# A change to a kernel

A Trainium2 kernel in raw Bass. Each change is traced through the code before it is run; then its result is given, and at the end why.

## The inputs

From the reference program:

~~~python
D_MODEL = 1024
BATCH = 1
SEQ = 1024
DEPTH = 1
CHUNK = 64
D_MIX = D_MODEL
GLA_W = D_MIX // 2
GLA_HEADS = 4
GLA_DV = GLA_W // GLA_HEADS
GLA_DK = GLA_DV // 2
GLA_QK_W = GLA_HEADS * GLA_DK
GLA_GATE_RANK = 16
GLA_GATE_TAU = 16.0
HGRN_W = D_MIX // 4
HGRN_HEADS = 4
HGRN_DV = HGRN_W // HGRN_HEADS
HGRN_DK = 64
HGRN_QK_W = HGRN_HEADS * HGRN_DK
SB_W = D_MIX - GLA_W - HGRN_W
SB_HEADS = 4
SB_DH = SB_W // SB_HEADS
SB_BLOCK = 128
IN_WIDTHS = (GLA_QK_W, GLA_QK_W, GLA_W, GLA_GATE_RANK, GLA_W,
             HGRN_QK_W, HGRN_QK_W, HGRN_W, HGRN_W,
             SB_W, SB_W, SB_W, SB_W)
D_IN = sum(IN_WIDTHS)
EPS = 1e-6
ROPE_THETA = 500000.0
Q_BLOCK = 128
A_HEADS = 8
A_KV_HEADS = 2
A_HEAD_DIM = 64
A_ROT_DIM = A_HEAD_DIM // 4
IDX_HEADS = 8
IDX_DIM = 64
IDX_ROT_DIM = IDX_DIM // 4
INDEX_TOPK_MAX = 256
B_HEADS = 8
B_Q_RANK = 256
B_KV_RANK = 128
B_NOPE_DIM = 64
B_ROPE_DIM = 32
B_V_DIM = 64
D_FF = 2816
CONV_WIDTH = 3
A_Q_W = A_HEADS * A_HEAD_DIM
def setup_inputs(seed=0):
    out = dict(first_inputs(seed))
    for name, value in second_inputs(seed + 1).items():
        if name != "x":
            out[name + "_2"] = value
    return out
def setup_inputs(seed=0):
    import zlib
    import numpy as np
    out = dict(_drawn_inputs(seed))
    spreads = {}
    factors = {'b_ada': 2.772,
     'b_gla_gate': 5.941,
     'gla_norm_w': 2.953,
     'hgrn_norm_w': 3.839,
     'norm_mix_g_2': 6.475,
     'idx_k_norm_g_2': 8.0,
     'q_a_norm_g_2': 8.0,
     'kv_a_norm_g_2': 8.0,
     'norm_ffn_g_2': 3.757,
     'conv_b_2': 7.852,
     'norm_final_g_2': 2.847}
    for name, (base, spread) in spreads.items():
        noise = np.random.default_rng([zlib.crc32(name.encode()), seed]).standard_normal(out[name].shape)
        drawn = base * np.exp(spread * noise) if base else spread * noise
        out[name] = __import__('jax').numpy.asarray(drawn.astype(out[name].dtype))
    for name, factor in factors.items():
        out[name] = (out[name] * factor).astype(out[name].dtype)
    return out
~~~

## The kernel

This version passes the check below. Parts that the changes do not touch are left out, as marked.

~~~python
import math
import numpy as np
import concourse.bass as bass
from concourse import mybir
F32 = mybir.dt.float32
U32 = mybir.dt.uint32
I32 = mybir.dt.int32
ALU = mybir.AluOpType
ACT = mybir.ActivationFunctionType
AX = mybir.AxisListType
P = 128
T = 1024
NT = T // P
# ... lines 14 to 17 left out
MASKED = -1e30
# ... lines 19 to 27 left out
TOPK = 256
# ... lines 29 to 33 left out
        self.sem, self.n = k.sem(name), 0
    def mark(self, ins):
        ins.then_inc(self.sem, 1)
        self.n += 1
        return self.n
class Weights:
# ... lines 40 to 52 left out
        _, blocks, width = self.chunks[n]
        return self.slot[n % self.RING][:, 0:blocks * width].rearrange("p (k n) -> p k n", n=width)
    def load(self, sp, n):
# ... lines 56 to 58 left out
        for at, src, width in self.chunks[n][0]:
            sp.dma_start(v[:, :, at:at + width], src.rearrange("(k p) n -> p k n", p=P)).then_inc(self.landed[i], 16)
# ... lines 61 to 71 left out
    def sem(self, name):
        self.own.append(self.nc.alloc_semaphore(name=name))
        return self.own[-1]
# ... lines 75 to 77 left out
        for sem in self.cleared:
            self.nc.release_semaphore(sem)
        for sem in self.own:
            self.nc.gpsimd.sem_clear(sem)
        self.own, self.cleared = [], self.own
def plan(nc, k):
# ... lines 84 to 91 left out
    k.small = place("small", [P, 256], 5)
# ... lines 93 to 123 left out
class NormTranspose:
    def __init__(self, nc, k, name, x, scratch, out=None):
        self.nc, self.k, self.x, self.scratch, self.bank0 = nc, k, x, scratch, 0
        self.out = x if out is None else out
        self.squares = k.small[:, 0:8]
        self.rms = k.small[:, 8:16]
        self.rstd = k.small[:, 16:24]
        self.root = k.small[:, 24:32]
# ... lines 132 to 134 left out
    def act_stats(self, act, ready):
        for i in range(NT):
            ready(act, i)
            self.nc.scalar.activation(self.scratch[:, i, :], self.x[:, i, :], ACT.Square,
                                      accum_out=self.squares[:, i:i + 1]).then_inc(self.summed, 1)
# ... lines 140 to 172 left out
def stage_input(nc, k):
# ... lines 174 to 178 left out
    ccol, cact, bcol = k.small[:, 32:40], k.small[:, 40:48], k.small[:, 48:64]
# ... lines 180 to 188 left out
    with nc.Block() as block:
        @block.sync
        def _(sp):
            for h in range(2):
                sp.dma_start(x[:, 4 * h:4 * h + 4, :], xd[4 * h:4 * h + 4].rearrange("i p d -> p i d")).then_inc(x_in[h], 16)
            for n in range(4):
                sp.dma_start(ada[:, n, :, :], wd[:, n * 512:(n + 1) * 512].rearrange("(k p) n -> p k n", p=P)).then_inc(ada_in[n], 16)
            k.w.load_up_to(sp, 0)
            for n in range(4, 6):
                sp.dma_start(ada[:, n, :, :], wd[:, n * 512:(n + 1) * 512].rearrange("(k p) n -> p k n", p=P)).then_inc(ada_in[n], 16)
            k.w.load_up_to(sp, 1)
        @block.gpsimd
        def _(pool):
# ... lines 202 to 208 left out
            pool.affine_select(out=k.strict[:, :], in_=k.strict[:, :], compare_op=ALU.is_gt, fill=0.0, base=0,
                               pattern=[[-1, P]], channel_multiplier=1).then_inc(built, 1)
            for l in range(7):
# ... lines 212 to 217 left out
                pool.affine_select(out=v, in_=v, compare_op=ALU.is_ge, fill=0.0, base=0,
# ... lines 219 to 221 left out
                pool.affine_select(out=v, in_=v, compare_op=ALU.is_ge, fill=0.0, base=h - 1,
                                   pattern=[[2 * h, nb], [0, h]], channel_multiplier=-1).then_inc(built, 1)
        @block.scalar
        def _(act):
            act.dma_start(ccol, k.c.rearrange("o (k p) -> p (o k)", p=P), allow_slow_non_contiguous=True).then_inc(vec_in, 16)
            act.dma_start(bcol, k.b_ada[0, 0:2 * D].rearrange("(k p) -> p k", p=P), allow_slow_non_contiguous=True).then_inc(vec_in, 16)
            act.dma_start(gate_bias[:, :], k.b_ada[0, 2 * D:3 * D].partition_broadcast(P)).then_inc(vec_in, 16)
            norm.act_stats(act, lambda e, i: e.wait_ge(x_in[i // 4], 16))
            act.wait_ge(vec_in, 48)
            nc.scalar.activation(cact, ccol, ACT.Silu).then_inc(silu_done, 1)
            norm.store(act, 0)
            act.wait_ge(cols_done, 2)
            act.wait_ge(norm.by_dve, NT)
            act.wait_ge(norm.by_act, NT)
            for b in range(0, KB, 2):
                nc.scalar.activation(k.hT[:, b, :], k.hT[:, b, :], ACT.Identity, bias=k.shiftcol[:, b:b + 1],
                                     scale=k.scalecol[:, b:b + 1]).then_inc(hmod, 1)
# ... lines 239 to 279 left out
class Projection:
    def __init__(self, nc, k, name, jobs, banks=8, src=None):
        self.nc, self.k, self.jobs, self.nb, self.src = nc, k, jobs, banks, src
        self.done = k.sem(f"{name}_product")
# ... lines 284 to 286 left out
        for job in jobs:
            count[job["by"]] += 1
            self.nth.append(count[job["by"]])
            k.w.freed[job["chunk"]] = (self.done, len(self.nth))
# ... lines 291 to 293 left out
    def pe_jobs(self, pe, lo, hi):
        k, w = self.k, self.k.w
        src = self.src if self.src is not None else k.hT
        for j in range(lo, hi):
            job = self.jobs[j]
            if j == 0 or self.jobs[j - 1]["chunk"] != job["chunk"]:
                w.wait(pe, job["chunk"])
# ... lines 301 to 303 left out
            wv = w.view(job["chunk"])
            for b in range(KB):
                if job["kind"] == "tokens":
                    i, c0, width = job["tile"], job["col"], job["width"]
                    ins = self.nc.tensor.matmul(self.bank(j)[:, 0:width], src[:, b, i * P:(i + 1) * P],
                                                wv[:, b, c0:c0 + width], start=(b == 0), stop=(b == KB - 1))
                else:
                    c, h = job["col"], job["half"]
                    ins = self.nc.tensor.matmul(self.bank(j), wv[:, b, c:c + P], src[:, b, h * 512:(h + 1) * 512],
                                                start=(b == 0), stop=(b == KB - 1))
            ins.then_inc(self.done, 1)
# ... lines 315 to 320 left out
def store_act(nc, out, src, how):
# ... lines 322 to 327 left out
    return nc.scalar.activation(out, src, ACT.Copy, scale=float(how))
def store_dve(nc, out, src, how):
    if how == "copy":
        return nc.vector.tensor_copy(out, src)
    return nc.vector.tensor_scalar(out, src, float(how), None, ALU.mult)
def job_out(job):
    if job["kind"] == "tokens":
        return job["dest"](job["tile"])
    return job["dest"][:, job["half"] * 512:(job["half"] + 1) * 512]
def run_stores(nc, proj, eng, who):
    for j, job in enumerate(proj.jobs):
        if job["by"] != who:
            continue
        width = job["width"] if job["kind"] == "tokens" else 512
        eng.wait_ge(proj.done, j + 1)
        store = store_act if who == "act" else store_dve
        store(nc, job_out(job), proj.bank(j)[:, 0:width], job["how"]).then_inc(proj.stored[who], 1)
# ... lines 345 to 358 left out
def softplus_act(nc, act, m, chain, ready):
# ... lines 360 to 362 left out
    n = chain.mark(nc.scalar.activation(m.t1[:, :, :], m.t1[:, :, :], ACT.Exp, scale=-1.0))
    act.wait_ge(chain.sem, n)
    return chain.mark(nc.scalar.activation(m.t1[:, :, :], m.t1[:, :, :], ACT.Ln, bias=1.0))
# ... lines 366 to 369 left out
def stage_gla_projection(nc, k):
# ... lines 371 to 375 left out
    bias = k.small[:, 64:66]
    jobs = []
# ... lines 378 to 383 left out
    proj = Projection(nc, k, "gla_proj", jobs, banks=6)
# ... lines 385 to 387 left out
    with nc.Block() as block:
        @block.sync
        def _(sp):
            k.w.load_up_to(sp, k.c_qfb + 1)
        @block.gpsimd
        def _(pool):
            n = Steps(k, "pool_step2")
            c = n.mark(pool.memset(m.keep[:, :], 1.0))
            pool.wait_ge(n.sem, c)
            pool.memset(m.keep[:, :].rearrange("p (i t) -> p i t", t=P)[:, :, 0:1], 0.0).then_inc(d.sem, 1)
        d.n += 1
        @block.scalar
        def _(act):
            act.dma_start(lra_w[:, :, :], k.w_in[0][:, LRA:GA].rearrange("(k p) n -> p k n", p=P)).then_inc(vec_in, 16)
            act.dma_start(gate2[:, :], k.w_gla_gate2[0]).then_inc(vec_in, 16)
            act.dma_start(bias, k.b_gla_gate[0].rearrange("(k p) -> p k", p=P), allow_slow_non_contiguous=True).then_inc(vec_in, 16)
            act.dma_start(m.gain[:, :], k.gla_norm_w[0].partition_broadcast(P)).then_inc(vec_in, 16)
            for h in range(2):
                act.wait_ge(lra_mm, h + 1)
                nc.scalar.activation(lraT[:, h * 512:(h + 1) * 512], k.banks[0:RANK, 6 + h, :], ACT.Copy).then_inc(lra_st, 1)
            run_stores(nc, proj, act, "act")
            softplus_act(nc, act, m, a, lambda e: e.wait_ge(z_st, 4))
# ... lines 410 to 428 left out
        def _(dve):
            def negated(g):
                for h in range(2):
                    dve.wait_ge(z_mm, 2 * g + h + 1)
                    nc.vector.tensor_scalar(m.t0[:, g, h * 512:(h + 1) * 512], k.banks[:, 6 + h, :], bias[:, g:g + 1], -1.0,
# ... lines 434 to 447 left out
def run_stores_range(nc, proj, eng, who, lo, hi):
    for j in range(lo, hi):
        job = proj.jobs[j]
        if job["by"] != who:
            continue
        width = job["width"] if job["kind"] == "tokens" else 512
        eng.wait_ge(proj.done, j + 1)
        store = store_act if who == "act" else store_dve
        store(nc, job_out(job), proj.bank(j)[:, 0:width], job["how"]).then_inc(proj.stored[who], 1)
def stage_hgrn_projection(nc, k):
    m = k.hgrn = Mixer(k, "hgrn", 64)
    lg, ex, tot, pr, lb, om = (k.small[:, c:c + 2] for c in (66, 68, 70, 72, 74, 76))
    jobs = []
# ... lines 461 to 466 left out
    proj = Projection(nc, k, "hgrn_proj", jobs)
    vec_in = k.sem("hgrn_vec_in")
    a, d = Steps(k, "hgrn_act"), Steps(k, "hgrn_dve")
    with nc.Block() as block:
        @block.sync
        def _(sp):
            k.w.load_up_to(sp, k.c_qkc + 1)
        @block.scalar
        def _(act):
# ... lines 476 to 479 left out
            a.mark(nc.scalar.activation(m.kT[:, :, :], m.t2[:, :, :], ACT.Sigmoid, scale=-1.0))
# ... lines 481 to 484 left out
            a.mark(nc.scalar.activation(m.t1[:, :, :], m.t1[:, :, :], ACT.Exp, scale=-1.0))
            act.wait_ge(a.sem, 4)
            a.mark(nc.scalar.activation(m.t1[:, :, :], m.t1[:, :, :], ACT.Ln, bias=1.0))
            act.wait_ge(a.sem, 5)
            a.mark(nc.scalar.activation(m.t0[:, :, :], m.t2[:, :, :], ACT.Exp, scale=-1.0))
# ... lines 490 to 493 left out
        def _(pe):
            proj.pe_jobs(pe, 0, len(jobs))
        @block.vector
        def _(dve):
            run_stores_range(nc, proj, dve, "dve", 0, 8)
            dve.wait_ge(vec_in, 32)
            d.mark(nc.vector.tensor_tensor(tot, lg, lg, ALU.subtract))
# ... lines 501 to 505 left out
            d.mark(nc.vector.tensor_tensor(lb, pr, pr, ALU.subtract))
# ... lines 507 to 509 left out
            for g in range(2):
                d.mark(nc.vector.tensor_scalar(m.t0[:, g, :], m.t0[:, g, :], 3e38, lb[:, g:g + 1], ALU.min, ALU.mult))
# ... lines 512 to 515 left out
            n = d.mark(nc.vector.scalar_tensor_tensor(out=m.t1[:, :, :], in0=m.t2[:, :, :], scalar=0.0, in1=m.t1[:, :, :],
                                                      op0=ALU.min, op1=ALU.subtract))
# ... lines 518 to 523 left out
def stage_gated_attention(nc, k, m, first_block):
# ... lines 525 to 528 left out
    S = p(f"{nm}_scores", [P, 2, NT, P], 176)
# ... lines 530 to 535 left out
    dec = k.small[:, 80:88]
    ssq, ms, root, rstd = (k.small[:, c:c + 16] for c in (96, 112, 128, 144))
# ... lines 538 to 554 left out
    with nc.Block() as block:
# ... lines 556 to 682 left out
        def _(dve):
            for g in range(2):
# ... lines 685 to 687 left out
                nc.vector.tensor_tensor(ke[:, :].rearrange("p (i t) -> p i t", t=P),
                                        b3[:, :, P - 1:P].to_broadcast([P, NT, P]), b3, ALU.subtract).then_inc(pre, 1)
                def differences(l):
# ... lines 691 to 696 left out
                    nc.vector.tensor_tensor(e[:, :, 0, :], mid, b4[:, :, 0, :], ALU.subtract).then_inc(diff, 1)
                    nc.vector.tensor_tensor(e[:, :, 1, :], b4[:, :, 1, :], mid, ALU.subtract).then_inc(diff, 1)
                differences(0)
                differences(1)
                nc.vector.memset(ST[:, 0, :], 0.0).then_inc(pre, 1) if g == 0 else nc.vector.memset(k.small[:, 79:80], 0.0).then_inc(pre, 1)
                dve.wait_ge(eb, 3 * g + 3)
                nc.vector.tensor_copy(k.small[:, 88:96], dec).then_inc(pre, 1)
                for st in range(8):
                    s = 8 * g + st
                    base = 4 if s % 2 == 0 else 0
                    for half in range(2):
                        for hh in range(2):
# ... lines 709 to 717 left out
                            else:
                                dve.wait_ge(picked, n - 3)
                                mask = k.levels[:, st - 1, :].bitcast(U32).unsqueeze(1).to_broadcast([P, 4, P])
                                nc.vector.copy_predicated(dst, mask, src).then_inc(picked, 1)
                    if st == 0:
# ... lines 723 to 726 left out
                        for i in range(NT - 1):
# ... lines 728 to 731 left out
                            else:
                                dve.wait_ge(rec, n0 + i)
                                nc.vector.scalar_tensor_tensor(out=ST[:, i + 1, :], in0=ST[:, i, :],
                                                               scalar=k.small[:, 88 + i:89 + i], in1=u,
                                                               op0=ALU.mult, op1=ALU.add).then_inc(rec, 1)
                        nc.vector.memset(k.small[:, 78:79], 0.0).then_inc(rec, 1)
# ... lines 738 to 754 left out
    jobs = []
# ... lines 756 to 762 left out
    proj = Projection(nc, k, "stick_proj", jobs)
    with nc.Block() as block:
        @block.sync
        def _(sp):
            k.w.load_up_to(sp, k.c_out[1])
        @block.scalar
        def _(act):
            run_stores(nc, proj, act, "act")
        @block.tensor
        def _(pe):
            proj.pe_jobs(pe, 0, len(jobs))
        @block.vector
        def _(dve):
            run_stores(nc, proj, dve, "dve")
def stage_stick_attention(nc, k):
    p = k.place
    A = p("sb_softplus", [P, 2, T], 136)
    B = p("sb_weight", [P, 2, T], 144)
# ... lines 781 to 799 left out
    with nc.Block() as block:
        @block.sync
        def _(sp):
            sp.dma_start(k.xres[:, :, :], k.x[0].rearrange("(i p) d -> p i d", p=P)).then_inc(x_in, 16)
        @block.scalar
        def _(act):
            def exponentials(n):
# ... lines 807 to 810 left out
                nc.scalar.activation(A[:, n % 2, 0:w], z(n), ACT.Exp, scale=sc).then_inc(e_done, 1)
                act.wait_ge(capped, n + 1)
                nc.scalar.activation(A[:, n % 2, 0:w], A[:, n % 2, 0:w], ACT.Ln, bias=1.0).then_inc(l_done, 1)
            exponentials(0)
            for n in range(N):
# ... lines 816 to 819 left out
                nc.scalar.activation(B[:, n % 2, 0:w], B[:, n % 2, 0:w], ACT.Exp).then_inc(w_done, 1)
# ... lines 821 to 827 left out
        def _(pe):
# ... lines 829 to 840 left out
            for n, (i, h) in enumerate(items):
# ... lines 842 to 844 left out
                for j in range(i + 1):
# ... lines 846 to 849 left out
                    ins = nc.tensor.transpose(k.banks[:, 4 + j // 4, (j % 4) * P:(j % 4 + 1) * P],
                                              B[:, n % 2, j * P:(j + 1) * P], k.ident[:, :])
# ... lines 852 to 865 left out
        def _(dve):
            c0 = d.mark(nc.vector.tensor_scalar(neg[:, :], k.strict[:, :], 1.0, -MASKED, ALU.subtract, ALU.mult))
# ... lines 868 to 885 left out
            for n, (i, h) in enumerate(items):
# ... lines 887 to 889 left out
                a, b = A[:, n % 2, 0:w], B[:, n % 2, 0:w]
# ... lines 891 to 899 left out
                c = d.mark(nc.vector.scalar_tensor_tensor(out=b, in0=z(n), scalar=sc, in1=b, op0=ALU.mult, op1=ALU.subtract))
# ... lines 901 to 905 left out
def stage_first_output(nc, k):
# ... lines 907 to 910 left out
    mixg = k.small[:, 160:168]
    sq1, ms1, rt1, rs1 = (k.small[:, c:c + 8] for c in (168, 176, 184, 192))
    jobs = [dict(chunk=k.c_out[h], kind="tokens", tile=i, col=0, width=512, by="dve", dest=h, how="gate")
            for i in range(NT) for h in range(2)]
    proj = Projection(nc, k, "first_out", jobs, banks=6, src=k.oT)
# ... lines 916 to 921 left out
    with nc.Block() as block:
        @block.sync
        def _(sp):
            sp.wait_ge(x1_done, NT)
            sp.dma_start(k.x1_dram.rearrange("(i p) d -> p i d", p=P), x[:, :, :]).then_inc(x1_out, 16)
            k.w.load_up_to(sp, k.c_akv)
            sp.wait_ge(x1_out, 16)
        @block.gpsimd
        def _(pool):
            pool.wait_ge(k.x_again, 16)
            for j, job in enumerate(jobs):
                i, h = job["tile"], job["dest"]
                pool.wait_ge(proj.stored["dve"], j + 1)
                xs = x[:, i, h * 512:(h + 1) * 512]
                pool.tensor_tensor(xs, xs, tmp[:, j % 2, :], ALU.add).then_inc(added, 1)
        @block.scalar
        def _(act):
            act.dma_start(fnw[:, :], k.final_norm_w.partition_broadcast(P)).then_inc(vec_in, 16)
            act.dma_start(mixg, k.norm_mix_g_2[0].rearrange("(k p) -> p k", p=P), allow_slow_non_contiguous=True).then_inc(vec_in, 16)
            for i in range(NT):
                act.wait_ge(added, 2 * i + 2)
                nc.scalar.activation(k.hT[:, i, :], x[:, i, :], ACT.Square, accum_out=sq1[:, i:i + 1]).then_inc(summed, 1)
            act.wait_ge(d.sem, 1)
            a.mark(nc.scalar.activation(rt1, ms1, ACT.Sqrt))
            act.wait_ge(summed, NT)
            norm.act_stats(act, lambda e, i: e.wait_ge(x1_done, i + 1))
            norm.store(act, 0)
        @block.tensor
        def _(pe):
            proj.pe_jobs(pe, 0, len(jobs))
            pe.wait_ge(proj.stored["dve"], len(jobs))
            norm.pe_transpose(pe)
        @block.vector
        def _(dve):
            for j, job in enumerate(jobs):
                dve.wait_ge(proj.done, j + 1)
                if j >= 2:
                    dve.wait_ge(added, j - 1)
                h = job["dest"]
# ... lines 961 to 979 left out
def rope_dve(nc, dve, d, x1, x2, cos, sin, t):
    V = nc.vector
# ... lines 982 to 986 left out
    d.mark(V.tensor_tensor(x1, t[0], t[1], ALU.subtract))
    return d.mark(V.tensor_tensor(x2, t[2], t[3], ALU.add))
def stage_second_projection(nc, k):
# ... lines 990 to 1002 left out
    sm = k.small
    k.posq, k.iw = p("pos_col", [P, NT], 7), p("iw", [P, NT, 8], 7.0625)
    posi = sm[:, 200:208].bitcast(I32)
# ... lines 1006 to 1011 left out
    jobs = token_jobs(k.c_aq, 0, 512, lambda i: aq[:, i, :], 64 ** -0.5)
# ... lines 1013 to 1015 left out
    proj = Projection(nc, k, "second_proj", jobs)
# ... lines 1017 to 1022 left out
    C2 = float(np.float32(np.round((2 * math.pi - C1) * 2 ** 20) / 2 ** 20))
    C3 = float(np.float32(2 * math.pi - C1 - C2))
    MAGIC = 1.5 * 2 ** 23
    freq = [float(THETA ** (-np.float32(2 * j) / np.float32(16))) for j in range(8)]
    freq += [float(THETA ** (-np.float32(2 * j) / np.float32(32))) for j in range(16)]
    with nc.Block() as block:
        @block.sync
        def _(sp):
            k.w.load_up_to(sp, k.c_gate[1])
        @block.gpsimd
        def _(pool):
            for f, v in enumerate(freq):
                pool.memset(inv[:, f:f + 1], v).then_inc(pl.sem, 1)
            pool.wait_ge(ready, 1)
            pool.tensor_copy(ik2[:, :, :].rearrange("p i (two f) -> p i two f", two=2),
                             mix[:, :, 0:64].unsqueeze(2).to_broadcast([P, NT, 2, 64])).then_inc(copies, 1)
            pool.wait_ge(ready, 2)
            for g in range(2):
                pool.tensor_copy(ak4[:, :, g * P:(g + 1) * P].rearrange("p i (two f) -> p i two f", two=2),
                                 k.akv[:, :, g * 64:(g + 1) * 64].unsqueeze(2).to_broadcast([P, NT, 2, 64])).then_inc(copies, 1)
        @block.scalar
        def _(act):
# ... lines 1045 to 1056 left out
            for i in range(NT):
# ... lines 1058 to 1064 left out
                for b in range(2):
                    nc.scalar.activation(k.cqT[:, b, tok], bk[:, 2 + b, :], ACT.Copy, scale=1.0).then_inc(by_act, 1)
# ... lines 1067 to 1095 left out
        def _(dve):
# ... lines 1097 to 1109 left out
            d.mark(V.tensor_scalar(turns, turns, MAGIC, None, ALU.subtract))
# ... lines 1111 to 1125 left out
            at = [0, 64, 320]
            for n, (c, w) in enumerate(cols):
                d.mark(V.tensor_tensor(sq[:, :, at[n]:at[n] + w], mix[:, :, c:c + w], mix[:, :, c:c + w], ALU.mult))
            dve.wait_ge(d.sem, d.n)
            for n, (c, w) in enumerate(cols):
                d.mark(V.tensor_reduce(ms[:, n, :], sq[:, :, at[n]:at[n] + w], AX.X, ALU.add))
            dve.wait_ge(d.sem, d.n)
            for n, (c, w) in enumerate(cols):
# ... lines 1134 to 1140 left out
            for n, (c, w) in enumerate(cols):
                d.mark(V.tensor_tensor(mix[:, :, c:c + w], mix[:, :, c:c + w], rs[:, n, :].unsqueeze(2).to_broadcast([P, NT, w]),
                                       ALU.mult))
            dve.wait_ge(d.sem, d.n)
            d.mark(V.tensor_tensor(mix[:, :, 0:64], mix[:, :, 0:64], ikg[:, :].unsqueeze(1).to_broadcast([P, NT, 64]), ALU.mult))
            d.mark(V.tensor_scalar(k.iw[:, :, :], mix[:, :, c_iw:c_iw + 8], float(np.float32(8 ** -0.5)), None, ALU.mult))
            dve.wait_ge(d.sem, d.n)
            def rope(x, heads, half, f0):
                t = [t4[:, c, 0:NT * heads * half].rearrange("p (i h f) -> p i h f", i=NT, h=heads) for c in range(4)]
                tab = [a[:, :, f0:f0 + half].unsqueeze(2).to_broadcast([P, NT, heads, half]) for a in (k.cos, k.sin)]
                rope_dve(nc, dve, d, x[:, :, :, 0:half], x[:, :, :, half:2 * half], tab[0], tab[1], t)
                dve.wait_ge(d.sem, d.n)
            heads = lambda a, w: a.rearrange("p i (h f) -> p i h f", f=w)
            rope(heads(mix[:, :, 0:64], 64), 1, 8, 0)
            V.memset(sm[:, 79:80], 0.0).then_inc(ready, 1)
            dve.wait_ge(ready, 1)
            rope(heads(k.akv[:, :, 0:128], 64), 2, 8, 0)
            V.memset(sm[:, 79:80], 0.0).then_inc(ready, 1)
            rope(heads(mix[:, :, c_kr:c_kr + 32], 32), 1, 16, 8)
            rope(heads(iq[:, :, :], 64), 8, 8, 0)
            dve.wait_ge(ready, 2)
            V.memset(sm[:, 79:80], 0.0).then_inc(ready, 1)
            rope(heads(aq[:, :, :], 64), 8, 8, 0)
            dve.wait_ge(ready, 3)
            V.memset(sm[:, 79:80], 0.0).then_inc(ready, 1)
            for i in range(NT):
                tok = slice(i * P, (i + 1) * P)
                dve.wait_ge(turned, 4 * i + 2)
                V.tensor_copy(k.iqT[:, :, tok], k.banks[:, 4 * (i % 2) + 1, :].rearrange("p (b t) -> p b t", t=P)).then_inc(by_dve, 1)
                dve.wait_ge(turned, 4 * i + 4)
                bk = k.banks[:, 4 * (i % 2) + 3, :]
                V.tensor_copy(k.ikT[:, tok], bk[:, 0:P]).then_inc(by_dve, 1)
                V.tensor_scalar(k.ckvT[:, tok], bk[:, P:2 * P], kvg[:, 0:1], None, ALU.mult).then_inc(by_dve, 1)
                V.tensor_copy(k.krT[64:96, tok], bk[64:96, 2 * P:3 * P]).then_inc(by_dve, 1)
            dve.wait_ge(by_act, 4 * NT)
            for b in range(2):
                d.mark(V.tensor_scalar(k.cqT[:, b, :], k.cqT[:, b, :], qg[:, b:b + 1], None, ALU.mult))
def stage_index_scores(nc, k):
    p = k.place
    k.isc = p("index_scores", [P, NT, T], 189)
    k.posrow = p("pos_row", [P, T], 125)
    R = p("index_relu", [P, 3, T], 96)
    posi = p("pos_row_int", [P, T], 108, I32)
    s = lambda n: k.sem("idx_" + n)
    pos_in, mm, relu, base, acc = s("pos_in"), s("product"), s("relu"), s("base"), s("sum")
    items = [(i, h) for i in range(NT) for h in range(8)]
    pair = lambda n: k.banks[:, 2 * (n % 4):2 * (n % 4) + 2, :].rearrange("p b c -> p (b c)")
    with nc.Block() as block:
        @block.scalar
        def _(act):
            act.dma_start(posi[:, :], k.positions_2[0].partition_broadcast(P)).then_inc(pos_in, 16)
            for n, (i, h) in enumerate(items):
                act.wait_ge(mm, n + 1)
                if n >= 3:
                    act.wait_ge(acc, n - 2)
                nc.scalar.activation(R[:, n % 3, :], pair(n), ACT.Relu).then_inc(relu, 1)
        @block.tensor
        def _(pe):
            for n, (i, h) in enumerate(items):
                rows = slice(64 * (h % 2), 64 * (h % 2) + 64)
                if n >= 4:
                    pe.wait_ge(relu, n - 3)
                for c in range(2):
                    ins = nc.tensor.matmul(pair(n)[:, c * 512:(c + 1) * 512], k.iqT[rows, h // 2, i * P:(i + 1) * P],
                                           k.ikT[rows, c * 512:(c + 1) * 512], start=True, stop=True)
                ins.then_inc(mm, 1)
        @block.vector
        def _(dve):
            dve.wait_ge(pos_in, 16)
            nc.vector.tensor_copy(k.posrow[:, :], posi[:, :]).then_inc(base, 1)
            dve.wait_ge(base, 1)
            for i in range(NT):
                nc.vector.tensor_scalar(k.isc[:, i, :], k.posrow[:, :], k.posq[:, i:i + 1], MASKED, ALU.is_gt,
                                        ALU.mult).then_inc(base, 1)
            for n, (i, h) in enumerate(items):
                dve.wait_ge(relu, n + 1)
                if h == 0:
                    dve.wait_ge(base, i + 2)
                else:
                    dve.wait_ge(acc, n)
                nc.vector.scalar_tensor_tensor(out=k.isc[:, i, :], in0=R[:, n % 3, :], scalar=k.iw[:, i, h:h + 1],
                                               in1=k.isc[:, i, :], op0=ALU.mult, op1=ALU.add).then_inc(acc, 1)
# ... lines 1223 to 1242 stand in the diff
        def _(sp):
            for j, job in enumerate(jobs):
                if j % 8 == 0:
                    k.w.load_up_to(sp, k.c_gate[0] + j // 8 + 1)
                sp.wait_ge(proj.stored["act"], j + 1)
                sp.dma_start(k.gate_dram[j // 2, :, (j % 2) * 512:(j % 2 + 1) * 512], stage[:, j % 4, :]).then_inc(gate_out[j % 4], 16)
# ... lines 1249 to 1257 stand in the diff
                nc.scalar.activation(stage[:, j % 4, :], proj.bank(j), ACT.Sigmoid).then_inc(proj.stored["act"], 1)
        @block.tensor
        def _(pe):
# ... lines 1261 to 1313 stand in the diff
    E = p(f"{name}_probs", [P, 2, T], at + 8)
    ET = p(f"{name}_probsT", [P, 2, NT, P], at + 16)
    otok = p(f"{name}_out_tok", [P, 2, 512], at + 24)
    low = p(f"{name}_minus_max", [P, NT * 8], at + 28)
    tot = p(f"{name}_total", [P, NT * 8], at + 28.25)
    inv = p(f"{name}_inverse", [P, NT * 8], at + 28.5)
    items = [(i, h) for i in range(NT) for h in range(8)]
    N = len(items)
    s = lambda n: k.sem(f"{name}_{n}")
    mm, logit, prob, turned = s("scores"), s("logits"), s("probs"), s("probs_turned")
    t_act, t_dve, pv, invd, otk, ot_mm, ot_st = s("pT_act"), s("pT_dve"), s("out"), s("inverse"), s("out_stored"), s("out_turned"), s("oT_stored")
    pair = lambda n: k.banks[:, 2 * (n % 2):2 * (n % 2) + 2, :].rearrange("p b c -> p (b c)")
    def act_program(act):
        def softmax(n):
            act.wait_ge(logit, n + 1)
            if n >= 2:
                act.wait_ge(turned, 2 * (n - 1))
            nc.scalar.activation(E[:, n % 2, :], L[:, n % 2, :], ACT.Exp, scale=-1.0, bias=low[:, n:n + 1],
                                 accum_out=tot[:, n:n + 1]).then_inc(prob, 1)
        softmax(0)
        for n, (i, h) in enumerate(items):
            if n + 1 < N:
                softmax(n + 1)
            act.wait_ge(turned, 2 * n + 1)
            if n >= 2:
                act.wait_ge(pv, n - 1)
            nc.scalar.activation(ET[:, n % 2, 0:4, :], k.banks[:, 4, :].rearrange("p (j t) -> p j t", t=P),
                                 ACT.Copy).then_inc(t_act, 1)
            if h == 1 and i:
                act.wait_ge(ot_mm, i)
                nc.scalar.activation(oT[:, :, (i - 1) * P:i * P], k.banks[:, 7, :].rearrange("p (b t) -> p b t", t=P),
                                     ACT.Copy).then_inc(ot_st, 1)
        act.wait_ge(ot_mm, NT)
        nc.scalar.activation(oT[:, :, T - P:T], k.banks[:, 7, :].rearrange("p (b t) -> p b t", t=P), ACT.Copy).then_inc(ot_st, 1)
    def pe_program(pe):
        def scores(n):
            i, h = items[n]
            if n >= 2:
                pe.wait_ge(logit, n - 1)
            for c in range(2):
                ins = nc.tensor.matmul(pair(n)[:, c * 512:(c + 1) * 512], q(h, i), kk(h, c), start=True, stop=True)
            ins.then_inc(mm, 1)
        def turn_out(i):
            pe.wait_ge(otk, i + 1)
            if i:
                pe.wait_ge(ot_st, i)
            for b in range(4):
                ins = nc.tensor.transpose(k.banks[:, 7, b * P:(b + 1) * P], otok[:, i % 2, b * P:(b + 1) * P], k.ident[:, :])
            ins.then_inc(ot_mm, 1)
        scores(0)
        scores(1)
        for n, (i, h) in enumerate(items):
            if n + 2 < N:
                scores(n + 2)
            pe.wait_ge(prob, n + 1)
            if n:
                pe.wait_ge(t_act, n)
                pe.wait_ge(t_dve, n)
            for j in range(NT):
                ins = nc.tensor.transpose(k.banks[:, 4 + j // 4, (j % 4) * P:(j % 4 + 1) * P],
                                          E[:, n % 2, j * P:(j + 1) * P], k.ident[:, :])
                if j % 4 == 3:
                    ins.then_inc(turned, 1)
            if h == 1 and i:
                turn_out(i - 1)
            pe.wait_ge(t_act, n + 1)
            if h == 0 and i:
                pe.wait_ge(otk, i)
            for j in range(NT):
                if j == 4:
                    pe.wait_ge(t_dve, n + 1)
                ins = nc.tensor.matmul(k.banks[:, 6, h * 64:(h + 1) * 64], ET[:, n % 2, j, :], v(h, j),
                                       start=(j == 0), stop=(j == NT - 1))
            ins.then_inc(pv, 1)
        turn_out(NT - 1)
    def dve_program(dve):
        def logits(n):
            i, h = items[n]
            dve.wait_ge(mm, n + 1)
            if n >= 2:
                dve.wait_ge(prob, n - 1)
            nc.vector.tensor_tensor_reduce(L[:, n % 2, :], pair(n), bias(dve, i), -scale, -MASKED, ALU.add, ALU.min,
                                           low[:, n:n + 1]).then_inc(logit, 1)
        logits(0)
        for n, (i, h) in enumerate(items):
# ... lines 1399 to 1415 left out
def stage_sparse_attention(nc, k):
    k.oaT = k.place("sparse_oT", [P, 4, T], 72)
    rows = lambda h: slice(64 * (h % 2), 64 * (h % 2) + 64)
    act_p, pe_p, dve_p, _ = attention(
# ... lines 1420 to 1423 left out
        lambda dve, i: k.isc[:, i, :], 1.0, k.oaT, 96)
# ... lines 1425 to 1428 left out
def stage_latent_projection(nc, k):
# ... lines 1430 to 1439 left out
    jobs = [("q", i, c) for i in range(NT) for c in range(2)] + [("v", i, 0) for i in range(NT)] + \
           [("k", h, c) for h in range(8) for c in range(2)]
    by = ["act" if n % 2 == 0 else "dve" for n in range(len(jobs))]
    with nc.Block() as block:
        @block.sync
        def _(sp):
            sp.dma_start(wuq[:, :, :], k.w_uq_2[0].rearrange("(k p) h f -> p k (h f)", p=P)).then_inc(w_in, 16)
            sp.dma_start(wuk[:, :], k.w_uk_2[0].rearrange("r h f -> r (h f)")).then_inc(w_in, 16)
            sp.dma_start(wuv[:, :], k.w_uv_2[0].rearrange("r h f -> r (h f)")).then_inc(w_in, 16)
# ... lines 1449 to 1456 left out
        def _(pool):
            for h in range(8):
                pool.tensor_copy(k.kf[64:96, h, :], k.krT[64:96, :]).then_inc(kr, 1)
        @block.scalar
        def _(act):
            for n in range(0, len(jobs), 2):
                out, src = dest(n)
                act.wait_ge(mm, n + 1)
                nc.scalar.activation(out, src, ACT.Copy).then_inc(st_a, 1)
            for i in range(NT):
                for b in range(0, 2):
                    if b == 0:
                        act.wait_ge(turned, 2 * i + 1)
                        nc.scalar.activation(k.qf[0:96, 0:4, i * P:(i + 1) * P],
                                             k.banks[0:96, 2 * (i % 2), :].rearrange("p (h t) -> p h t", t=P), ACT.Copy).then_inc(q_a, 1)
        @block.tensor
        def _(pe):
            pe.wait_ge(w_in, 48)
            for n, (kind, a, c) in enumerate(jobs):
# ... lines 1476 to 1500 left out
        def _(dve):
            for n in range(1, len(jobs), 2):
# ... lines 1503 to 1505 left out
                if n == 15:
# ... lines 1507 to 1514 left out
                    nc.vector.memset(k.small[:, 79:80], 0.0).then_inc(ready, 1)
# ... lines 1516 to 1519 left out
def stage_latent_attention(nc, k):
# ... lines 1521 to 1526 left out
    def bias(dve, i):
# ... lines 1528 to 1531 left out
    act_p, pe_p, dve_p, logit = attention(
# ... lines 1533 to 1536 left out
        bias, float(np.float32(96 ** -0.5)), k.obT, 92)
    with nc.Block() as block:
        @block.gpsimd
        def _(pool):
            for i in range(NT):
                if i >= 2:
                    pool.wait_ge(logit, 8 * (i - 1))
                pool.tensor_scalar(pen[:, i % 2, :], k.posrow[:, :], k.posq[:, i:i + 1], MASKED, ALU.is_gt,
                                   ALU.mult).then_inc(made, 1)
# ... lines 1546 to 1548 left out
def stage_merge(nc, k):
# ... lines 1550 to 1554 left out
    ffng = k.small[:, 232:240]
# ... lines 1556 to 1560 left out
    jobs = [dict(chunk=k.c_out2[h], kind="tokens", tile=i, col=0, width=512, by="dve", dest=h, how="add")
            for i in range(NT) for h in range(2)]
    proj = Projection(nc, k, "second_out", jobs, banks=8, src=mT)
    norm = NormTranspose(nc, k, "norm3", k.h2, k.hT, p("h2_normed", [P, NT, D], 100))
    ga = lambda n: k.gate_dram[n]
    with nc.Block() as block:
        @block.sync
        def _(sp):
            for n in range(KB):
                if n >= 2:
                    sp.wait_ge(st_a, 2 * (n - 1))
                    sp.wait_ge(st_b, 2 * (n - 1))
                for br in range(2):
                    sp.dma_start(gates[:, 2 * (n % 2) + br, :], ga(8 * br + n)).then_inc(g_in[n % 2], 16)
                if n == 0:
                    sp.dma_start(k.h2[:, :, :], k.x1_dram.rearrange("(i p) d -> p i d", p=P)).then_inc(x1_in, 16)
            k.w.load_up_to(sp, k.c_up[1])
        @block.gpsimd
        def _(pool):
            for n in range(16):
                pool.wait_ge(st_a, n + 1)
                pool.wait_ge(st_b, n + 1)
                pool.tensor_tensor(mT[:, n // 2, (n % 2) * 512:(n % 2 + 1) * 512], pa[:, n % 2, :], pb[:, n % 2, :],
                                   ALU.add).then_inc(merged, 1)
        @block.scalar
        def _(act):
            act.dma_start(ffng, k.norm_ffn_g_2[0].rearrange("(k p) -> p k", p=P), allow_slow_non_contiguous=True).then_inc(vec_in, 16)
            norm.act_stats(act, lambda e, i: e.wait_ge(proj.stored["dve"], 2 * i + 2))
            norm.store(act, 0)
        @block.tensor
        def _(pe):
            for n in range(16):
                f, c = n // 2, n % 2
                for br, (chunk, src, mm, st) in enumerate(((k.c_ba, k.oaT, mm_a, st_a), (k.c_bb, k.obT, mm_b, st_b))):
# ... lines 1595 to 1608 left out
        def _(dve):
            for n in range(16):
# ... lines 1611 to 1613 left out
                for br, (buf, mm, st) in enumerate(((pa, mm_a, st_a), (pb, mm_b, st_b))):
# ... lines 1615 to 1620 left out
            for j, job in enumerate(jobs):
                i, h = job["tile"], job["dest"]
                dve.wait_ge(proj.done, j + 1)
# ... lines 1624 to 1633 left out
def stage_ffn_up(nc, k):
# ... lines 1635 to 1642 left out
    for n, c in enumerate(k.c_up):
        k.w.freed[c] = (mm, 4 * n + 4)
    pair = lambda n: k.banks[:, 2 * (n % 4):2 * (n % 4) + 2, :].rearrange("p b c -> p (b c)")
    with nc.Block() as block:
        @block.sync
        def _(sp):
            k.w.load_up_to(sp, k.c_down[0][1])
        @block.gpsimd
        def _(pool):
            for f in range(FBLK):
                pool.wait_ge(gate, f + 1)
                pool.wait_ge(y2, 2 * f + 2)
                b = 2 * (f % 2)
                pool.tensor_tensor(k.act[:, f, :], Y[:, b, :], Y[:, b + 1, :], ALU.mult).then_inc(out, 1)
        @block.scalar
        def _(act):
# ... lines 1659 to 1663 left out
            for n in range(2 * FBLK + 2):
                if n < 2 * FBLK:
# ... lines 1666 to 1670 left out
                    nc.scalar.activation(Y[:, 2 * (f % 2) + v, :], pair(n), ACT.Identity, bias=cb[:, c:c + 1],
                                         scale=cw[:, 2, c:c + 1]).then_inc(y0, 1)
# ... lines 1673 to 1693 left out
        def _(dve):
            dve.wait_ge(vec_in, 64)
            for n in range(2 * FBLK):
                f, v = n // 2, n % 2
                c, y = f + v * FBLK, Y[:, 2 * (f % 2) + v, :]
                dve.wait_ge(y0, n + 1)
                nc.vector.scalar_tensor_tensor(out=y[:, 1:T], in0=pair(n)[:, 0:T - 1], scalar=cw[:, 1, c:c + 1],
                                               in1=y[:, 1:T], op0=ALU.mult, op1=ALU.add).then_inc(y1, 1)
                dve.wait_ge(y1, n + 1)
                nc.vector.scalar_tensor_tensor(out=y[:, 2:T], in0=pair(n)[:, 0:T - 2], scalar=cw[:, 0, c:c + 1],
                                               in1=y[:, 2:T], op0=ALU.mult, op1=ALU.add).then_inc(y2, 1)
def stage_ffn_down(nc, k):
# ... lines 1706 to 1709 left out
    vec_in, part, done, added, summed = (s(n) for n in ("vec_in", "part", "product", "added", "summed"))
    out = k.output_stored
    rstd_s, root_s, mean_s, fin = s("rstd"), s("root"), s("mean"), s("normed")
    sq, ms, rt, rs = (k.small[:, c:c + 8] for c in (168, 176, 184, 192))
# ... lines 1714 to 1718 left out
    with nc.Block() as block:
        @block.sync
        def _(sp):
            k.w.load_up_to(sp, k.c_down[1][2])
            for i in range(NT):
                sp.wait_ge(fin, i + 1)
                sp.dma_start(k.out[0, i * P:(i + 1) * P, :], x[:, i, :]).then_inc(out, 16)
            sp.wait_ge(out, 16 * NT)
        @block.scalar
        def _(act):
            act.dma_start(row[:, :], k.norm_final_g_2.partition_broadcast(P)).then_inc(vec_in, 16)
            for i in range(NT):
                act.wait_ge(added, NT + i + 1)
                nc.scalar.activation(k.hT[:, i, :], x[:, i, :], ACT.Square, accum_out=sq[:, i:i + 1]).then_inc(summed, 1)
                act.wait_ge(mean_s, i + 1)
                nc.scalar.activation(rt[:, i:i + 1], ms[:, i:i + 1], ACT.Sqrt).then_inc(root_s, 1)
        @block.tensor
        def _(pe):
            for h in range(2):
                for g in range(3):
# ... lines 1739 to 1742 left out
                    for i in range(NT):
# ... lines 1744 to 1749 left out
                        if last:
                            ins.then_inc(done if i < NT - 1 else part, 1)
# ... lines 1752 to 1754 left out
        def _(dve):
# ... lines 1756 to 1764 left out
            for h in range(2):
                for i in range(NT):
                    if i < NT - 1:
                        dve.wait_ge(done, 7 * h + i + 1)
# ... lines 1769 to 1863 left out
~~~

## The check

Each version is built for the chip and then run in the instruction-level simulator with its race detector on. The run must end, and the outputs must be finite and agree with the reference within bounds. A version can fail by a data race, a semaphore race, a deadlock, NaN or inf, wrong values, a read of memory that it has not written, or a refusal by the build. The simulator fills memory that was never written with NaN and refuses most reads of bytes that still belong to an earlier tile. The race detector takes semaphore waits and drains, with what follows from them, as order. Queue order serves between TensorE's matmuls and transposes, except in the row-tile case below; on another engine it does not order a compute instruction's write after an earlier compute instruction's read, whatever the distance. It also counts as data races, when nothing orders them, two engines on one PSUM bank and 32-partition quadrant, reads included; two matmuls from different row tiles of one tiling mode into one bank and quadrant; and two Pool instructions in which different Q7 cores both read or both write the same 16 partitions, the cores being counted from each operand's start partition. A wait on an engine's compute instruction covers its earlier compute instructions. Most reads of SBUF or PSUM bytes last written under another tensor's name are refused, padding included.

## Change 1, to the kernel above

~~~diff
--- before.py
+++ after.py
@@ -1223,20 +1223,27 @@
 def stage_select(nc, k):
     p = k.place
     V = nc.vector
+    SPLIT = 5
+    BIG = 3e38
     junk = p("count_scratch", [P, 2, T], 96)
-    G, Q, RK = p("above", [P, T], 104), p("equal", [P, T], 108), p("rank", [P, T], 112)
+    junk_act = p("sign_scratch", [P, T], 104)
+    Q, RK, G, B = (p(n, [P, 2, T], at) for n, at in (("equal", 40), ("rank", 48), ("above", 56), ("below", 64)))
     stage = p("gate_stage", [P, 4, 512], 116)
-    ints = p("threshold_bits", [P, 6, NT], 6.25, I32)
-    key, cand, sign, flip, took = (ints[:, c, :] for c in range(5))
-    thr = ints[:, 5, :].bitcast(F32)
+    ints = p("threshold_bits", [P, 4, NT], 6.25, I32)
+    best, cand, took = (ints[:, c, :] for c in range(3))
+    thr = best.bitcast(F32)
     cnt = k.small[:, 216:224]
     left = k.small[:, 224:232]
+    least = k.small[:, 240:248]
     jobs = []
     for c in range(16):
         jobs += feature_jobs(k.c_gate[c // 4], (c % 4) * P, None, "sigmoid", "act")
     proj = Projection(nc, k, "gates", jobs)
     d = Steps(k, "select_dve")
     cs = Steps(k, "select_count")
+    tried, signs = k.sem("candidate"), k.sem("signs_summed")
+    selq, below = k.sem("excluded_equal"), k.sem("below_threshold")
+    cut, biased = k.sem("threshold_done"), k.sem("bias_done")
     gate_out = [k.sem(f"gate_out_{i}") for i in range(4)]
     with nc.Block() as block:
         @block.sync
@@ -1249,9 +1256,32 @@
             k.w.load_up_to(sp, k.c_bb)
             for g in gate_out:
                 sp.wait_ge(g, 16 * len(jobs) // 4)
+        @block.gpsimd
+        def _(pool):
+            pool.wait_ge(cut, 1)
+            pool.wait_ge(proj.done, len(jobs))
+            for i in range(NT):
+                if i >= 2:
+                    pool.wait_ge(biased, i - 1)
+                pool.tensor_scalar(B[:, i % 2, :], k.isc[:, i, :], thr[:, i:i + 1], MASKED, ALU.is_lt, ALU.mult).then_inc(below, 1)
+                if i:
+                    j = i - 1
+                    pool.wait_ge(selq, j + 1)
+                    pool.wait_ge(below, j + 1)
+                    pool.tensor_tensor(k.isc[:, j, :], B[:, j % 2, :], G[:, j % 2, :], ALU.add).then_inc(biased, 1)
+            pool.wait_ge(selq, NT)
+            pool.wait_ge(below, NT)
+            pool.tensor_tensor(k.isc[:, NT - 1, :], B[:, (NT - 1) % 2, :], G[:, (NT - 1) % 2, :], ALU.add).then_inc(biased, 1)
         @block.scalar
         def _(act):
-            for j, job in enumerate(jobs):
+            for bit in range(32):
+                act.wait_ge(tried, bit + 1)
+                for i in range(SPLIT, NT):
+                    if bit or i > SPLIT:
+                        act.wait_ge(signs, (NT - SPLIT) * bit + i - SPLIT)
+                    nc.scalar.activation(junk_act[:, :], k.isc[:, i, :], ACT.Sign, scale=-1.0, bias=cand.bitcast(F32)[:, i:i + 1],
+                                         accum_out=cnt[:, i:i + 1]).then_inc(signs, 1)
+                j = bit
                 act.wait_ge(proj.done, j + 1)
                 if j >= 4:
                     act.wait_ge(gate_out[j % 4], 16 * (j // 4))
@@ -1261,53 +1291,50 @@
             proj.pe_jobs(pe, 0, len(jobs))
         @block.vector
         def _(dve):
-            d.mark(V.memset(key, 0))
-            dve.wait_ge(d.sem, d.n)
+            def step(ins):
+                d.mark(ins)
+                dve.wait_ge(d.sem, d.n)
             top = -2 ** 31
-            def ordered_to_float():
-                d.mark(V.tensor_scalar(sign, cand, 31, -1, ALU.arith_shift_right, ALU.bitwise_xor))
-                dve.wait_ge(d.sem, d.n)
-                d.mark(V.tensor_scalar(flip, sign, top, None, ALU.bitwise_or))
-                dve.wait_ge(d.sem, d.n)
-                d.mark(V.tensor_tensor(thr.bitcast(I32), cand, flip, ALU.bitwise_xor))
-                dve.wait_ge(d.sem, d.n)
-            for bit in range(31, -1, -1):
-                d.mark(V.tensor_scalar(cand, key, top if bit == 31 else 1 << bit, None, ALU.bitwise_or))
-                dve.wait_ge(d.sem, d.n)
-                ordered_to_float()
-                for i in range(NT):
+            for n, bit in enumerate(range(31, -1, -1)):
+                if n == 0:
+                    V.memset(cand, 0).then_inc(tried, 1)
+                else:
+                    V.tensor_scalar(cand, best, 1 << bit, None, ALU.bitwise_xor).then_inc(tried, 1)
+                dve.wait_ge(tried, n + 1)
+                for i in range(SPLIT):
                     if cs.n >= 2:
                         dve.wait_ge(cs.sem, cs.n - 1)
-                    cs.mark(V.tensor_scalar(junk[:, i % 2, :], k.isc[:, i, :], thr[:, i:i + 1], 0.0, ALU.is_ge, ALU.add,
+                    cs.mark(V.tensor_scalar(junk[:, i % 2, :], k.isc[:, i, :], cand.bitcast(F32)[:, i:i + 1], 0.0, ALU.is_ge, ALU.add,
                                             accum_out=cnt[:, i:i + 1]))
                 dve.wait_ge(cs.sem, cs.n)
-                d.mark(V.tensor_scalar(took, cnt, float(TOPK), None, ALU.is_ge))
-                dve.wait_ge(d.sem, d.n)
-                if bit:
-                    d.mark(V.tensor_scalar(took, took, bit, None, ALU.logical_shift_left))
-                    dve.wait_ge(d.sem, d.n)
-                d.mark(V.tensor_tensor(key, key, took, ALU.bitwise_or))
-                dve.wait_ge(d.sem, d.n)
-            d.mark(V.tensor_copy(cand, key))
-            dve.wait_ge(d.sem, d.n)
-            ordered_to_float()
+                dve.wait_ge(signs, (NT - SPLIT) * (n + 1))
+                d.mark(V.tensor_scalar(took[:, 0:SPLIT], cnt[:, 0:SPLIT], float(TOPK), None, ALU.is_ge))
+                step(V.tensor_scalar(took[:, SPLIT:NT], cnt[:, SPLIT:NT], float(T - 2 * TOPK), None, ALU.is_le))
+                if n == 0:
+                    step(V.tensor_scalar(best, took, 1.0, None, ALU.subtract))
+                else:
+                    step(V.copy_predicated(best, took.bitcast(U32), cand))
+            for i in range(SPLIT, NT):
+                x, t = k.isc[:, i, :], thr[:, i:i + 1]
+                step(V.tensor_scalar(junk[:, 0, :], x, t, 0.0, ALU.is_gt, ALU.add, accum_out=cnt[:, i:i + 1]))
+                step(V.tensor_scalar(junk[:, 0, :], x, t, BIG, ALU.is_le, ALU.mult))
+                step(V.tensor_tensor_reduce(junk[:, 1, :], junk[:, 0, :], x, 1.0, BIG, ALU.add, ALU.min, least[:, i:i + 1]))
+            step(V.tensor_scalar(took[:, SPLIT:NT], cnt[:, SPLIT:NT], float(TOPK), None, ALU.is_ge))
+            step(V.copy_predicated(best[:, SPLIT:NT], took[:, SPLIT:NT].bitcast(U32), least[:, SPLIT:NT].bitcast(I32)))
+            step(V.tensor_scalar(thr, thr, MASKED / 2, None, ALU.max))
+            V.memset(k.small[:, 79:80], 0.0).then_inc(cut, 1)
+            dve.wait_ge(proj.done, len(jobs))
             for i in range(NT):
-                x, t = k.isc[:, i, :], thr[:, i:i + 1]
-                d.mark(V.tensor_scalar(G[:, :], x, t, 0.0, ALU.is_gt, ALU.add, accum_out=cnt[:, i:i + 1]))
-                d.mark(V.tensor_scalar(Q[:, :], x, t, None, ALU.is_equal))
-                dve.wait_ge(d.sem, d.n)
+                x, t, c = k.isc[:, i, :], thr[:, i:i + 1], i % 2
+                d.mark(V.tensor_scalar(junk[:, c, :], x, t, 0.0, ALU.is_gt, ALU.add, accum_out=cnt[:, i:i + 1]))
+                step(V.tensor_scalar(Q[:, c, :], x, t, None, ALU.is_equal))
                 d.mark(V.tensor_scalar(left[:, i:i + 1], cnt[:, i:i + 1], -1.0, float(TOPK), ALU.mult, ALU.add))
-                d.mark(V.tensor_tensor_scan(RK[:, :], Q[:, :], Q[:, :], 0.0, ALU.add, ALU.max))
-                dve.wait_ge(d.sem, d.n)
-                d.mark(V.scalar_tensor_tensor(out=Q[:, :], in0=RK[:, :], scalar=left[:, i:i + 1], in1=Q[:, :],
-                                              op0=ALU.is_le, op1=ALU.mult))
-                dve.wait_ge(d.sem, d.n)
-                d.mark(V.tensor_tensor(G[:, :], G[:, :], Q[:, :], ALU.add))
-                dve.wait_ge(d.sem, d.n)
-                d.mark(V.scalar_tensor_tensor(out=G[:, :], in0=x, scalar=MASKED / 2, in1=G[:, :], op0=ALU.is_gt, op1=ALU.mult))
-                dve.wait_ge(d.sem, d.n)
-                d.mark(V.tensor_scalar(x, G[:, :], 1.0, -MASKED, ALU.subtract, ALU.mult))
-                dve.wait_ge(d.sem, d.n)
+                step(V.tensor_tensor_scan(RK[:, c, :], Q[:, c, :], Q[:, c, :], 0.0, ALU.add, ALU.max))
+                step(V.tensor_scalar(RK[:, c, :], RK[:, c, :], left[:, i:i + 1], MASKED, ALU.is_gt, ALU.mult))
+                if i >= 2:
+                    dve.wait_ge(biased, i - 1)
+                V.tensor_tensor(G[:, c, :], RK[:, c, :], Q[:, c, :], ALU.mult).then_inc(selq, 1)
+            dve.wait_ge(biased, NT)
 def attention(nc, k, name, q, kk, v, bias, scale, oT, at):
     p = k.place
     L = p(f"{name}_logits", [P, 2, T], at)
~~~

### Trace

**Step 1. The diff, hunk by hunk.**
- Buffers: adds `SPLIT = 5`, `BIG = 3e38` and `junk_act` at 104. `Q, RK, G, B` become two-slot 8 KiB tiles at 40, 48, 56 and 64. `ints` shrinks to `best`, `cand`, `took` and a spare column. `thr` is `best` seen as F32, and `least` is `k.small[:, 240:248]`.
- Semaphores: `tried, signs, selq, below, cut, biased`.
- Pool: a new program makes B and writes `isc`.
- ACT: in each of 32 rounds, three Sign sums over tiles 5 to 7, then one gate job.
- DVE: the search now runs on raw float bits. A correction for tiles 5 to 7 follows, then a loop making G for Pool.

**Step 2. Does the bit search find the right threshold?** Round 0 has `V.memset(cand, 0)`, so the candidate is 0.0. Then `best = took - 1` is 0 if taken, otherwise -1, which is all ones. In the positive case each xor sets a bit and raises the value. In the negative case it clears a magnitude bit and also raises the value: 0xFFFFFFFF ^ 1<<30 = 0xBFFFFFFF, about -2. A taken candidate replaces `best`, so the largest accepted value results.

**Step 3. Can a candidate be NaN or inf?** On the positive side, 0x7F800000 needs 0x7F000000 (1.7e38) accepted first, and scores are not that large. On the negative side, take a row with fewer than 256 live keys. 0xBFFFFFFF, 0xDFFFFFFF and 0xEFFFFFFF (-1.6e29) are refused. 0xF7FFFFFF (-1e34) has count 1024 and is taken. Bit 27 is then clear, so the exponent is never all ones. No NaN is compared.

**Step 4. Is the Sign count equivalent?** ACT computes sign(cand - x). With L below, e equal and T = 1024, the sum is 2L + e - 1024. The test `is_le` against `T - 2*TOPK` = 512 means 2L + e <= 1536. For e = 0 that is L <= 768, hence at least 256 at or above.

At a unique 256th value, L = 768 and e = 1 gives 1537, a refusal. The search then stops just below. The correction counts x > t; if that is at least 256, `least` replaces `best`. `least` is the minimum of x plus 3e38 where x <= t, and stays finite. In a tie that is accepted, fewer than 256 lie above and `best` stays. Both branches yield the true threshold.

**Step 5. The masked rows.** Equal entries at -1e30 have L = 0 and e <= 1024, so -1e30 is accepted. `max` with -5e29 lifts `thr`. B is then -1e30 for masked keys and Q is zero.

For live rows, RK becomes 0 or -1e30 by `is_gt left`, and G = RK*Q excludes surplus ties. B and G never both hit, so B + G is 0 (or -0) or -1e30, as the removed code left it.

**Step 6. ACT and DVE in the rounds.** At bit 0 ACT waits `tried` 1, then `signs` 1 and 2 between its writes of `junk_act`. At bit 15, i = 5 it waits 45. At bit 31, i = 7 it waits 95. DVE waits `3*(n+1)`: 3, 48, 96.

Is `cand` overwritten while ACT reads it? DVE passes the `signs` wait and a `step` before the next xor. Is `cnt[:, 5:8]` rewritten while DVE reads it? ACT needs the next `tried`, issued after the `step` whose wait covers both `took` instructions. DVE's own sums use columns 0 to 4.

With five tiles, slot 0 of `junk` ends one round and starts the next; `dve.wait_ge(cs.sem, cs.n)` lies between.

**Step 7. Deadlock?** `feature_jobs` yields two halves for each of 16 columns, so `j = bit` covers 32 jobs, which agrees with `16 * len(jobs) // 4`. ACT's gate job waits on PE and on SP's stores. The printed waits there go back to `stored["act"]` and `proj.done`, not to DVE. DVE waits for ACT's signs of round n, which need only gate jobs before n. DVE and Pool wait for `proj.done` 32 only after all rounds. No cycle appears.

**Step 8. The new tiles at 40 to 72.** The placement of `k.hT` is in lines left out. Both writers, Pool (B) and DVE (Q, RK, G), wait `proj.done` for all jobs first, so a matmul source there has been read. Other tenants of those bytes cannot be formed from the printed lines. All four tiles are written under their own names before being read.

**Step 9. Pool's loop.** i = 0: B slot 0, `below` 1. i = 1: slot 1, then waits `selq` 1 and `below` 1 and writes `isc` tile 0. i = 2: waits `biased` 1, and slot 0 is free. i = 7: waits `biased` 6, then writes tile 6. The tail waits 8 and 8 and writes tile 7.

Does DVE still read tile j when it is overwritten? `selq` j+1 is on the last instruction of that tile, and a wait covers earlier ones. ACT's reads of `isc` precede `cut` through DVE's `signs` wait. Pool's own read of tile j is covered by `below`. The Q7 cores start at partition 0 for every operand.

**Step 10. DVE's loop.** G slot 0 at i = 2 waits `biased` 1. Q slot 0 at i = 2 overwrites what the `selq` instruction of tile 0 read; the `step` waits of tile 1 are on later DVE instructions and cover it. `left` is marked before the scan's `step`, so it has landed before RK reads it. The closing `biased` 8 hands `isc` over.

**Step 11. Operands.** Pool touches only SBUF, and its compare-then-multiply form with a pointer scalar stands in the latent stage. Sign is among ScalarE's functions, and the Trainium skill lists its budget at 1 ULP. Pointer biases are F32 views.

`copy_predicated` moves I32 bit patterns above 2^24. The Trainium skill says integer operands are converted to fp32 inside VectorE, exact only below 2^24. It does not say whether a predicated copy converts. Rounding here would turn 0xBFFFFFFF into 0xC0000000 and spoil the search. The removed `V.tensor_copy(cand, key)` carried full I32 keys, but that is a different instruction. No printed line shows a conversion, so this stays a residual risk.

**Step 12. Weighing.** No race, cycle or wrong count was found. The riskiest new access is Pool writing `isc` in place beside DVE and ACT reads, closed by `pool.wait_ge(selq, j + 1)` together with `cut`. Remaining doubts are the predicated integer copy and unseen placements at 40 to 72. The forecast is that it passes.

Verdict before the run: it passes the check (chance of passing: 78 in 100).

### Result

The version passed the check.

## Why change 1 passed

A near version failed with a data race:

~~~text
RaceCondition: Single-core race (core 0)
WRITE(equal_6579) without proper synchronization with prior op READ(hT_57) which is PE instruction #2829, but this WRITE is only synchronized with PE instructions through #2828.
Prior Instruction I-7300 :  PE Matmult wait:S[gates_stored_act]>=24 out=[dt.float32@banks_set+3584:[[4096, 128], [1, 512]]] in=[dt.float32@hT_57_set+512:[[8192, 128], [1, 512]], dt.float32@weights_0_55_set+384:[[4096, 128], [1, 128]]] start_tensor_calc=True stop_tensor_calc=False tile_size=(128, 128) tile_position=(0, 0) 
[cut]
~~~

From that version to this one:

~~~diff
--- before.py
+++ after.py
@@ -1260,4 +1260,5 @@
         def _(pool):
             pool.wait_ge(cut, 1)
+            pool.wait_ge(proj.done, len(jobs))
             for i in range(NT):
                 if i >= 2:
@@ -1323,4 +1324,5 @@
             step(V.tensor_scalar(thr, thr, MASKED / 2, None, ALU.max))
             V.memset(k.small[:, 79:80], 0.0).then_inc(cut, 1)
+            dve.wait_ge(proj.done, len(jobs))
             for i in range(NT):
                 x, t, c = k.isc[:, i, :], thr[:, i:i + 1], i % 2
~~~

The place most easily broken is the reuse of the gate projection's source. The change puts `equal` at 40, and the near version's message shows that it overlaps `hT`, which PE still reads as `src`. The removed code kept `equal` at 108, so it raised no such question.

The message names the pair. The read waits `S[gates_stored_act]>=24` and writes at element 3584 = 7 × 512, bank 7. With eight banks that is job 31, and offset 512 in `hT` is its first block, second half. ACT sums round 31's signs before it takes gate job 31. DVE's wait for `signs` 96 therefore carries ACT's wait for `proj.done` only up to job 30, which fits "only synchronized with PE instructions through #2828".

`dve.wait_ge(proj.done, len(jobs))` adds job 31 before the loop that writes Q, RK and G. `pool.wait_ge(proj.done, len(jobs))` does the same for B at 64; `cut` alone carried no more than DVE had. Pool's half of the fault was not run by itself, and `hT`'s full extent is not printed.

The deciding rule is the check's: only waits, drains and what follows from them order a DVE write after a PE read. The code supplies both waits.

The trace in hindsight. The forecast was right. Step 8 decided it: both writers "wait `proj.done` for all jobs first, so a matmul source there has been read". That is exactly what the near version lacked. 

Step 12 ranked Pool's in-place `isc` write above this reuse, yet the reuse was closed. Steps 7 and 8 touched left-out lines, namely the body of `feature_jobs` and the placement of `hT`.

The pass settles two doubts for the simulator only: the predicated integer copy gave a usable threshold, and the tiles from 40 to 72 were accepted. Neither is settled for the chip.

To carry over. When a change places new tiles over a matmul source still in use, find the last PE job each writer's waits reach; a wait inherited through another engine can stop one job short.
